# A change to a kernel

A Trainium2 kernel in Tile. Each change is traced through the code before it is run; then its result is given, and at the end why.

## The inputs

From the reference program:

~~~python
D_MODEL = 1024
BATCH = 1
SEQ = 1024
DEPTH = 2
DEC_BATCH = 8
DEC_SEQ = 1
PAST_LEN = 4096
PAGE_SIZE = 128
D_POOL = D_MODEL // 4
POOL_WINDOWS = (2, 4, 8, 16)
N_POOL_GROUPS = 4
POOL_GC = D_POOL // N_POOL_GROUPS
POOL_BUF = 15
D_SGU = D_MODEL // 4
CHUNK = 128
N_SGU_GROUPS = 4
SGU_GC = D_SGU // N_SGU_GROUPS
HEAD_DIM = 64
N_HEADS = (D_MODEL // 2) // HEAD_DIM
N_KV_HEADS = 2
Q_PER_KV = N_HEADS // N_KV_HEADS
D_ATTN = N_HEADS * HEAD_DIM
D_KV = N_KV_HEADS * HEAD_DIM
WINDOW = 128
BLOCK = 128
ROPE_THETA = 10000.0
N_BRANCHES = 3
SPLIT_SIZES = (D_POOL, D_POOL, D_SGU, D_SGU, D_SGU, D_ATTN, D_KV, D_KV, D_ATTN, N_BRANCHES * D_MODEL)
D_IN = 2 * D_POOL + 3 * D_SGU + 2 * D_ATTN + 2 * D_KV + N_BRANCHES * D_MODEL
V_OFF = 2 * D_POOL + 3 * D_SGU + D_ATTN + D_KV
ALPHA = (2.0 * DEPTH) ** 0.25
BETA = (8.0 * DEPTH) ** -0.25
LN_EPS = 1e-5
NEG_INF = -1e30
kernel_name = "hybrid_pool_sgu_swa_decoder_step"
_drawn_inputs = setup_inputs
def setup_inputs(seed: int = 0) -> dict:
    key = jax.random.key(seed)
    ks = jax.random.split(key, 20)
    f32 = jnp.float32
    nrm = lambda k, s: jax.random.normal(k, s, dtype=f32)
    w_in = nrm(ks[5], (DEPTH, D_MODEL, D_IN)) * D_MODEL ** -0.5
    w_in = w_in.at[:, :, V_OFF:V_OFF + D_KV].multiply(BETA)
    return {
        "x_prompt": nrm(ks[0], (BATCH, SEQ, D_MODEL)),
        "x_sample": nrm(ks[1], (DEC_BATCH, DEC_SEQ, D_MODEL)),
        "state_pool": nrm(ks[2], (DEPTH, DEC_BATCH, POOL_BUF, D_POOL)),
        "cache_k_win": nrm(ks[3], (DEPTH, DEC_BATCH, WINDOW, N_KV_HEADS, HEAD_DIM)),
        "cache_v_win": nrm(ks[4], (DEPTH, DEC_BATCH, WINDOW, N_KV_HEADS, HEAD_DIM)),
        "w_in": w_in,
        "b_gate": 0.02 * nrm(ks[6], (DEPTH, N_BRANCHES, D_MODEL)),
        "pool_w": nrm(ks[7], (DEPTH, N_POOL_GROUPS, POOL_GC, POOL_GC)) * POOL_GC ** -0.5,
        "pool_scale": 1.0 + 0.1 * nrm(ks[8], (DEPTH, D_POOL)),
        "sgu_ln_g": 1.0 + 0.1 * nrm(ks[9], (DEPTH, D_SGU)),
        "sgu_ln_b": 0.02 * nrm(ks[10], (DEPTH, D_SGU)),
        "sgu_w": nrm(ks[11], (DEPTH, N_SGU_GROUPS, CHUNK, CHUNK)) * CHUNK ** -0.5,
        "sgu_b": 1.0 + 0.1 * nrm(ks[12], (DEPTH, N_SGU_GROUPS, CHUNK)),
        "attn_sinks": 0.5 * nrm(ks[13], (DEPTH, N_HEADS)),
        "w_proj_a": nrm(ks[14], (DEPTH, D_POOL, D_MODEL)) * D_POOL ** -0.5 * BETA,
        "w_proj_b": nrm(ks[15], (DEPTH, D_SGU, D_MODEL)) * D_SGU ** -0.5 * BETA,
        "w_proj_c": nrm(ks[16], (DEPTH, D_ATTN, D_MODEL)) * D_ATTN ** -0.5 * BETA,
        "w_out": nrm(ks[17], (DEPTH, D_MODEL, D_MODEL)) * D_MODEL ** -0.5 * BETA,
        "ln_g": 1.0 + 0.1 * nrm(ks[18], (DEPTH, D_MODEL)),
        "ln_b": 0.02 * nrm(ks[19], (DEPTH, D_MODEL)),
    }
def setup_inputs(seed=0):
    import zlib
    import numpy as np
    out = dict(_drawn_inputs(seed))
    spreads = {}
    factors = {'b_gate': 8.0,
     'pool_scale': 8.0,
     'sgu_ln_b': 2.739,
     'sgu_b': 7.159,
     'attn_sinks': 33.448,
     'w_proj_c': 4.652}
    for name, (base, spread) in spreads.items():
        noise = np.random.default_rng([zlib.crc32(name.encode()), seed]).standard_normal(out[name].shape)
        drawn = base * np.exp(spread * noise) if base else spread * noise
        out[name] = __import__('jax').numpy.asarray(drawn.astype(out[name].dtype))
    for name, factor in factors.items():
        out[name] = (out[name] * factor).astype(out[name].dtype)
    return out
~~~

## The kernel

This version passes the check below. Parts that the changes do not touch are left out, as marked.

~~~python
from collections import deque
from contextlib import ExitStack
import concourse.bass as bass
import concourse.tile as tile
from concourse import mybir
from concourse._compat import with_exitstack
F32 = mybir.dt.float32
F32R = mybir.dt.float32r
AF = mybir.ActivationFunctionType
ALU = mybir.AluOpType
AX = mybir.AxisListType
PSUM = bass.MemoryType.PSUM
DRAM = bass.MemoryType.DRAM
L = 2
HT = 516
S = 1024
NB = 8
NS = 8
T = S + NS
DM = 1024
SEGS = ((0, 384), (384, 384), (768, 264))
ALPHA = 4.0 ** 0.25
EPS = 1e-5
class Jobs:
    def __init__(self):
        self.tick = 0
        self.lists = [deque(), deque(), deque(), deque()]
        self.pace = 1.45
        self.at = {}
        self.free = 0
    def add(self, which, run, key=None, after=()):
        self.lists[which].append((run, key, after))
    def mark(self, key):
        self.at[key] = self.tick
    def _run(self, q):
        run, key, _ = q.popleft()
        pe = run()
        if key is not None:
            self.mark(key)
        return pe is not False
    def _ready(self, q):
        return q and all(k in self.at and self.tick >= self.at[k] + lag for k, lag in q[0][2])
    def pump(self):
        self.tick += 1
        self._pump()
        if self._ready(self.lists[3]):
            self._run(self.lists[3])
    def _pump(self):
        for i in (0, 2, 1):
            q = self.lists[i]
            while self._ready(q):
                if i == 1 and self.tick < self.free:
                    break
                if self._run(q):
                    if i == 1:
                        self.free = max(self.free, self.tick - 1) + self.pace
                    return
    def need(self, key):
        if key in self.at:
            return
        q = next(q for q in self.lists if any(j[1] == key for j in q))
        while key not in self.at:
            for k, _ in q[0][2]:
                self.need(k)
            self._run(q)
class Feed:
    def __init__(self, nc, new, items):
        self.nc, self.new, self.items, self.raw = nc, new, deque(items), deque()
    def stage(self, n=1):
        for _ in range(n):
            if self.items:
                src = self.items.popleft()
                c = src.free_size()
                t = self.new()[:, 0:c]
                self.nc.sync.dma_start(out=t, in_=src)
                self.raw.append(t)
def split(nc, h, lo, raw, eng=None):
    nc.scalar.activation(h, raw, AF.Copy)
    (eng or nc.vector).tensor_tensor(lo, raw, h.bitcast(F32), op=ALU.subtract)
@with_exitstack
def trunk_kernel(
    ctx: ExitStack,
    tc: tile.TileContext,
    xb, xs, xp, xst, wA, wB, wS, wP, wO, lcol, lrow, kcT, ck, cv, hist, ln, tab, c_a, c_b,
    y_o, ys_o, spp_o, kp_o, vp_o, sps_o, ks_o, vs_o, cv_o,
):
    nc = tc.nc
    V, A, G, PE, SP = nc.vector, nc.scalar, nc.gpsimd, nc.tensor, nc.sync
    const = ctx.enter_context(tc.tile_pool(name="const", bufs=1))
    lay = ctx.enter_context(tc.tile_pool(name="lay", bufs=1))
    big = ctx.enter_context(tc.tile_pool(name="big", bufs=1))
    wrp = ctx.enter_context(tc.tile_pool(name="wrp", bufs=6))
    stp = ctx.enter_context(tc.tile_pool(name="stp", bufs=3))
    wlp = ctx.enter_context(tc.tile_pool(name="wlp", bufs=4))
    whp = ctx.enter_context(tc.tile_pool(name="whp", bufs=4))
    w2 = ctx.enter_context(tc.tile_pool(name="w2", bufs=4))
    app = ctx.enter_context(tc.tile_pool(name="app", bufs=4))
    sm = ctx.enter_context(tc.tile_pool(name="sm", bufs=4))
    acc = ctx.enter_context(tc.tile_pool(name="acc", bufs=4, space=PSUM))
    att = ctx.enter_context(tc.tile_pool(name="att", bufs=4, space=PSUM))
    drm = ctx.enter_context(tc.tile_pool(name="drm", bufs=1, space=DRAM))
    ctx.enter_context(tc.manual_schedule())
    def t_acc():
        return acc.tile([128, 512], F32, tag="acc", name="acc")
    def t_two():
        return t_acc(), t_acc()
    def t_att():
        return att.tile([128, 512], F32, tag="att", name="att")
    def t_w2():
        return w2.tile([128, HT], F32, tag="w2", name="w2")
    def t_ap():
        return app.tile([128, HT], F32, tag="ap", name="ap")
    def t_st(dt=F32):
        return stp.tile([128, HT], dt, tag="st", name="st")
    def t_sm(n, name, bufs=4):
        return sm.tile([128, n], F32, tag=name, name=name, bufs=bufs)
    def t_u(s, shape, dt=F32, name="u"):
        return big.tile([128] + shape, dt, tag=s, name=f"{name}{s}")
    def t_p(dt=F32R, name="p"):
        return big.tile([128, 4, T], dt, tag="p", name=name)
    XH = big.tile([128, 8, T], F32R, name="XH")
    XL = big.tile([128, 8, T], F32R, name="XL")
    XS = big.tile([128, 8, 40], F32R, name="XS")
    x2d = [drm.tile([128, DM], F32, name=f"x2d{b}") for b in range(NB)]
    x2d.append(drm.tile([NS, DM], F32, name="x2ds"))
    vnd = drm.tile([128, NB, 256], F32, name="vnd")
    vnsd = drm.tile([NS, 256], F32, name="vnsd")
    gd = [[drm.tile([128, T], F32, name=f"gd{i}{d}") for d in range(8)] for i in range(3)]
    def row_bcast(src, n, parts=128):
        return bass.AP(tensor=src.tensor, offset=src.offset, ap=[[0, parts], [1, n]])
    def blk(b):
        return slice(b * 128, b * 128 + 128) if b < NB else slice(S, T)
    def rows(b):
        return 128 if b < NB else NS
    def order():
        for l in range(L):
# ... lines 137 to 146 left out
    feed = Feed(nc, lambda: wrp.tile([128, 512], F32, tag="wr", name="wr"), order())
    todo, ready, cur = deque(), deque(), {}
    def entry(raw, stage=0):
        n = raw.free_size()
        h = whp.tile([128, 512], F32R, tag="wh", name="wh")
        lo = wlp.tile([128, 512], F32R, tag="wl", name="wl")
        split(nc, h[:, 0:n], lo[:, 0:n], raw)
        ready.append((h, lo))
        feed.stage(stage)
    def prep(n=1):
        for _ in range(n):
            if todo:
                todo.popleft()()
    def plan(l):
        for _ in range(10):
            todo.append(lambda: entry(feed.raw.popleft(), 1))
        sums = {}
        def first(p):
            a11, a21, a22, a12 = [feed.raw[i] for i in range(4)]
            s1, s2 = t_st(), t_st()
            G.tensor_tensor(s1[:, 0:512], a21, a22, op=ALU.add)
            G.tensor_tensor(s2[:, 0:512], s1[:, 0:512], a11, op=ALU.subtract)
            sums[p] = [s1[:, 0:512], s2[:, 0:512]]
        def second(p):
            raws = [feed.raw.popleft() for _ in range(4)]
            a11, a21, a22, a12 = raws
            s4 = t_st()
            G.tensor_tensor(s4[:, 0:512], a12, sums[p][1], op=ALU.subtract)
            G.tensor_tensor(a21, a11, a21, op=ALU.subtract)
            sums[p] += [a21, s4[:, 0:512], a22, a12]
            entry(a11, 1)
        def a22(p):
            entry(sums[p][4], 2)
            if p < 17:
                first(p + 1)
        for p in range(18):
            if p == 0:
                todo.append(lambda: (first(0), second(0)))
            else:
                todo.append(lambda p=p: second(p))
            todo.append(lambda p=p: entry(sums[p][1]))
            todo.append(lambda p=p: entry(sums[p][5]))
            todo.append(lambda p=p: entry(sums[p][2], 1))
            todo.append(lambda p=p: entry(sums[p][0]))
            todo.append(lambda p=p: a22(p))
            todo.append(lambda p=p: entry(sums.pop(p)[3]))
        for d in range(8):
            for _ in range(2):
                todo.append(lambda: entry(feed.raw.popleft(), 1))
            if d >= 4:
                todo.append(lambda: cur["w0"].prep())
    class Slices:
        def __init__(self, slots, cols=512):
            self.h, self.lo, self.slots, self.cols = {}, {}, slots, cols
        def prep(self, n=1):
            for _ in range(n):
                k, c = len(self.h), self.cols
                if k < 8:
                    if len(self.slots) == 4 and k == 0:
                        self.p = t_p(name="slp")
                    t = self.p[:, k] if len(self.slots) == 4 and k < 4 else t_u(self.slots[k % len(self.slots)], [T], F32R, "sl")
                    self.h[k], self.lo[k] = t[:, 0:c], t[:, 512:512 + c]
                    split(nc, self.h[k], self.lo[k], feed.raw.popleft())
                    feed.stage()
    ident = const.tile([128, 128], F32, name="ident")
    cb = const.tile([128, 428], F32, name="cb")
    mask = cb[:, 0:384]
    rc = cb[:, 384:416].rearrange("p (j t) -> p j t", j=2)
    iw = cb[:, 416:420]
    dm = cb[0:64, 420:428]
    mhalf = const.tile([128, 1], F32, name="mhalf")
    LC = {}
    def load_layer(l):
        c = LC[l]
        t = lay.tile([128, 1055], F32, name="lcol")
        SP.dma_start(out=t, in_=lcol[l])
        c["v"], c["skr"] = t[:, 0:30], t[0:64, 1054:1055]
        c["bs"] = t[:, 30:286].rearrange("p (j t) -> p j t", j=2)
        c["bd"] = t[:, 286:542].rearrange("p (j t) -> p j t", j=2)
        c["wT"] = t[:, 542:1054].rearrange("p (g t) -> p g t", g=4)
    def load_rows(l):
        c = LC[l] = {}
        r = lay.tile([128, 520], F32, name="lrow")
        SP.dma_start(out=r, in_=row_bcast(lrow[l], 520))
        c["sg"], c["sb"], c["sk"] = r[:, 0:256], r[:, 256:512], r[:, 512:520]
    def prep_layer(l):
        c = LC[l]
        c["skn"] = lay.tile([128, 8], F32, name="skn")
        V.tensor_scalar(c["skn"], c["sk"], -1.0, None, op0=ALU.mult)
        c["skrn"] = lay.tile([64, 1], F32, name="skrn")
        V.tensor_scalar(c["skrn"], c["skr"], -1.0, None, op0=ALU.mult)
        c["h"] = lay.tile([128, 26], F32, name="halves")
        V.tensor_scalar(c["h"], c["v"][:, 0:26], 0.5, None, op0=ALU.mult)
        for g in range(4):
            G.affine_select(c["wT"][:, g, :], c["wT"][:, g, :], pattern=[[1, 128]], base=0,
                            channel_multiplier=-1, compare_op=ALU.is_ge, fill=0.0)
    def load_ln(l):
        c = LC[l]
        t = [t_ap()[:, 0:512] for _ in range(4)]
        c["lng"], c["lnb"] = t[0:2], t[2:4]
        for i, t in enumerate(c["lng"] + c["lnb"]):
            SP.dma_start(out=t, in_=row_bcast(ln[l, i * 512:i * 512 + 512], 512))
    def rstd_of(mv, n, eps):
        V.tensor_scalar(mv[:n, 1:2], mv[:n, 1:2], eps, None, op0=ALU.add)
        G.tensor_tensor(mv[:n, 1:2], mv[:n, 1:2], mhalf[:n], op=ALU.pow)
    def mm_rows(b, w, jobs, late=False):
        p, n = t_acc(), w.cols
        if b < NB:
            terms = [[(XH, w.h[k], k), (XH, w.lo[k], k), (XL, w.h[k], k)] for k in range(8)]
            if late:
                terms = [t[0:2] for t in terms] + [t[2:3] for t in terms]
            for i, t in enumerate(terms):
                for j, (x, c, k) in enumerate(t):
                    PE.matmul(p[:, 0:n], x[:, k, blk(b)], c, start=(i == 0 and j == 0),
                              stop=(i == len(terms) - 1 and j == len(t) - 1))
                if i % 2:
                    jobs.pump()
            return p
        for k in range(8):
            for j, c in enumerate((w.h[k], w.lo[k])):
                PE.matmul(p[0:40, 0:n], XS[:, k, :], c, start=(k == 0 and j == 0), stop=(k == 7 and j == 1))
            if k % 2:
                jobs.pump()
        t = t_w2()
        A.activation(t[0:NS, 0:n], p[32:32 + NS, 0:n], AF.Copy)
        V.tensor_tensor(t[0:NS, 0:n], t[0:NS, 0:n], p[0:NS, 0:n], op=ALU.add)
        return t[:, 0:n]
    def stack_sample():
        A.activation(XS[:, :, 0:NS], XH[:, :, S:T].bitcast(F32), AF.Copy)
        V.tensor_copy(XS[:, :, 32:32 + NS], XL[:, :, S:T].bitcast(F32))
    class Layer:
        def __init__(self, l):
            self.l, self.c, self.jobs = l, LC[l], Jobs()
            self.s, self.pt, self.res, self.rr, self.row, self.y = [{} for _ in range(6)]
            self.late, self.step, self.out = deque(), 0, []
            self.jobs.pace = 2.8
            self.kT = t_u("u10", [T], F32, "kT")
            self.v = t_u("u11", [NB, 128], F32, "v")
            self.vs = lay.tile([NS, 128], F32, name="vs")
        def a0(self, b, w, late=False):
            self.a0_post(b, mm_rows(b, w, self.jobs, late))
        def a0_post(self, b, p):
            l, n, c = self.l, rows(b), self.c
            v_dst = self.v[:, b, :] if b < NB else self.vs
            vn_dst = t_w2()[:, 0:256]
            A.activation(v_dst[:n], p[:n, 0:128], AF.Copy)
            sv = t_sm(8, "sv", 3)
            st, mv = sv[:, 0:6], sv[:, 6:8]
            V.bn_stats(st[:n], p[:n, 128:384])
            V.bn_aggr(mv[:n], st[:n])
            rstd_of(mv, n, EPS)
            vn = vn_dst[:n]
            V.scalar_tensor_tensor(vn, p[:n, 128:384], mv[:n, 0:1], c["sg"][:n], op0=ALU.subtract, op1=ALU.mult)
            V.scalar_tensor_tensor(vn, vn, mv[:n, 1:2], c["sb"][:n], op0=ALU.mult, op1=ALU.add)
            self.send()
            if b < NB:
                self.out.append((vnd[:, b], vn_dst))
            if b == NB - 1:
                self.out.append((vp_o[l], v_dst))
            elif b == NB:
                self.out += [(vs_o[l, :, 127, :], self.vs), (cv_o[l], vn), (vnsd, vn)]
        def send(self):
            for dst, src in self.out:
                SP.dma_start(out=dst, in_=src)
            self.out = []
        def load_tab(self):
            self.tab = [t_u(f"u{6 + i}", [T], F32, "tab") for i in range(2)]
            for i in range(2):
                SP.dma_start(out=self.tab[i], in_=tab[i])
        def rope(self, j):
            w = ready.popleft(), ready.popleft()
            cos, sin = self.tab
            for s in range(3):
                p, e, n = self.unit(w, s)
                if s < 2 and len(ready) < 2:
                    prep()
                if s == 1:
                    self.send()
                dst, t = (self.kT if j == 0 else self.ycr[:, j - 1, :])[:, e], t_w2()
                for a in range(0, 128, 32):
                    b = a ^ 32
                    A.activation(t[a:a + 32, 0:n], p[b:b + 32], AF.Copy)
                V.tensor_tensor(dst, p, cos[:, e], op=ALU.mult)
                V.tensor_tensor(t[:, 0:n], t[:, 0:n], sin[:, e], op=ALU.mult)
                V.tensor_tensor(dst, dst, t[:, 0:n], op=ALU.add)
            if j == 0:
                G.tensor_copy(self.ke[:, :, 128], self.kT[:, S:T])
                self.jobs.mark("k")
                self.jobs.add(0, self.keys_out, None, [("k", 16)])
        def keys_out(self):
            l, ps, t = self.l, t_att(), t_w2()
            PE.transpose(ps[:, 0:128], self.kT[:, S - 128:S], ident)
            PE.transpose(ps[:NS, 128:256], self.kT[:, S:T], ident)
            A.activation(t[:, 0:128], ps[:, 0:128], AF.Copy)
            A.activation(t[:NS, 128:256], ps[:NS, 128:256], AF.Copy)
            A.dma_start(out=kp_o[l], in_=t[:, 0:128])
            A.dma_start(out=ks_o[l, :, 127, :], in_=t[:NS, 128:256])
        def open_p(self):
            self.ycr = t_p(F32, "yc")
        def load_sample(self):
            l = self.l
            self.ke = t_u("u4", [NS, 129], F32, "ke")
            self.vc = t_u("u5", [NS, 128], F32, "vc")
            SP.dma_start(out=self.ke[:, :, 0:128], in_=kcT[l])
            SP.dma_start(out=self.vc, in_=cv[l].rearrange("b s d -> s b d"))
            for s_out, s_in in ((ks_o, ck), (vs_o, cv)):
                SP.dma_start(out=s_out[l, :, 0:127, :], in_=s_in[l, :, 1:128, :])
        def open_m(self):
            smp = t_u("u8", [960], F32, "smp")
            self.qz, self.ss = smp[:, 0:576], smp[:, 576:960]
            G.memset(self.qz, 0.0)
        def fill_q(self):
            qd = self.qz.rearrange("p (a b) -> p a b", b=72)
            for kv in range(2):
                h = kv * 64
                A.activation(qd[h:h + 64, :, kv * 4:kv * 4 + 4], self.ycr[h:h + 64, :, S:T].rearrange("p g b -> p b g"),
                             AF.Copy, scale=-0.125)
            return False
        def att_keys(self, n):
            if n == 0:
                ks = [t_u(f"u{4 + kv}", [1024], F32R, "ks") for kv in range(2)]
                self.ks = [t[:, 0:768].rearrange("p (a s t) -> p a s t", a=2, s=3) for t in ks]
                self.qs = [t[:, 768:1024].rearrange("p (g t) -> p g t", g=2) for t in ks]
            for kv in range(2):
                h, o, ks = kv * 64, 64 - kv * 64, self.ks[kv][:, :, n % 3]
                src = self.kT[h:h + 64, blk(n)]
                for r in (h, o):
                    G.tensor_copy(ks[r:r + 64, 0], src)
                for r in (h, o):
                    G.tensor_tensor(ks[r:r + 64, 1], src, ks[h:h + 64, 0].bitcast(F32), op=ALU.subtract)
            return False
        def att_query(self, q):
            n, p, kv = q
            h, o, qs = kv * 64, 64 - kv * 64, self.qs[kv]
            src = self.ycr[h:h + 64, 2 * p:2 * p + 2, blk(n)]
            A.activation(qs[h:h + 64], src, AF.Copy, scale=-0.125)
            V.scalar_tensor_tensor(qs[o:o + 64], src, -0.125, qs[h:h + 64].bitcast(F32), op0=ALU.mult, op1=ALU.subtract)
            return False
        def att_sides(self, n):
            if n == 0:
                return (0,)
            return (n - 1, n) if n % 3 else (n, n - 1)
        def two(self, t):
            return t[:, 0:2], t[:, 2:4]
# ... lines 391 to 413 left out
        def att_norm(self, q):
            st, nm, su = self.s[q]
            w = 256 if q[0] else 128
            V.tensor_tensor(su, su, nm, op=ALU.add)
            V.reciprocal(su, su)
            for i in range(2):
                o = st[:, i * 256:i * 256 + w]
                V.tensor_scalar(o, o, su[:, i:i + 1], None, op0=ALU.mult)
            return False
        def att_tr(self, q):
            st = self.s.pop(q)[0]
            ps = t_att()
            w = 512 if q[0] else 256
            for side in range(2 if q[0] else 1):
                for i in range(2):
                    o = (side * 2 + i) * 128
                    PE.transpose(ps[:, o:o + 128], st[:, i * 256 + side * 128:i * 256 + side * 128 + 128], ident)
            t = self.pt[q] = t_ap()
            A.activation(t[:, 0:w], ps[:, 0:w], AF.Copy)
# ... lines 433 to 446 left out
        def queue_att(self):
            J = self.jobs
            qs = [(n, p, kv) for n in range(NB) for p in range(2) for kv in range(2)]
            def keys(n):
                J.add(1, lambda: self.att_keys(n), ("K", n), [("k", 5)])
            def query(q):
                if 0 < q[0] < NB - 1 and q[1:] == (0, 1):
                    keys(q[0] + 1)
                J.add(1, lambda: self.att_query(q), ("Q", q), [("rope", 3)])
            def sc(q):
                J.add(1, lambda: self.att_scores(q), ("S", q), [(("Q", q), 1), (("K", 1), 4)])
            def norm(q):
                J.add(1, lambda: self.att_norm(q), ("N", q), [(("S", q), 2)])
            def tr(q):
                n, p, kv = q
                J.add(1, lambda: self.att_tr(q), ("T", q), [(("N", q), 4 if q == qs[0] else 1)])
            def pv(q):
                n, p, kv = q
                if kv:
                    J.add(1, lambda: self.att_pv(n, p), ("P", n, p), [(("T", q), 1)])
# ... lines 467 to 499 left out
        def sample_tr(self):
            ps = t_att()
            PE.transpose(ps[:, 0:64], self.ss[:64, 0:128], ident[:64, :64])
            PE.transpose(ps[:NS, 64:128], self.ss[:64, 136:144], ident[:64, :64])
            V.tensor_copy(self.ss[:, 256:320], ps[:, 0:64])
            V.tensor_copy(self.ss[:NS, 320:384], ps[:NS, 64:128])
        def sample_pv(self):
            ps = t_att()
            PE.matmul(ps[:, 0:64], self.vs, self.ss[:NS, 320:384], start=True, stop=False)
            for b in range(NS):
                PE.matmul(ps[:, b * 8:b * 8 + 8], self.vc[:, b, :], self.ss[:, 256 + b * 8:264 + b * 8],
                          start=False, stop=(b == 7))
            pv = ps[:, 0:64].rearrange("p (b k g) -> p k g b", b=NS, k=2)
            for kv in range(2):
                h = kv * 64
                V.tensor_copy(self.ycr[h:h + 64, :, S:T], pv[h:h + 64, kv])
        def queue_sample(self):
            J = self.jobs
            J.add(0, self.fill_q, "qz", [("rope", 5)])
            J.add(0, self.sample_scores, "ss", [("qz", 3)])
            J.add(0, self.sample_tr, "st", [("ss", 4)])
            J.add(0, self.sample_pv, "sp", [("st", 4)])
        def unit(self, w, s):
            o, n = SEGS[s]
            p = t_acc()
            for k in range(8):
                (h, lo), c = w[k // 4], slice(k % 4 * 128, k % 4 * 128 + 128)
                for j, (a, b) in enumerate(((h, XH), (h, XL), (lo, XH))):
                    PE.matmul(p[:, 0:n], a[:, c], b[:, k, o:o + n], start=(k == 0 and j == 0), stop=(k == 7 and j == 2))
                if k % 2:
                    self.jobs.pump()
            return p[:, 0:n], slice(o, o + n), n
        def silu2(self, p, n, dst):
            t = t_w2()
            A.activation(t[:, 0:n], p, AF.Tanh, scale=0.5)
            V.scalar_tensor_tensor(dst, t[:, 0:n], 1.0, p, op0=ALU.add, op1=ALU.mult)
        def out_of(self, O, c, q, s):
            o = q * HT + s * 258
            return O[c][:, o:o + 258]
        def pair_xa(self):
            self.xa = O = [t_u(f"u{6 + j}", [T], F32, "xa") for j in range(2)]
            def use(c, q, s, p):
                if (c, q) == (0, 0):
                    A.activation(self.out_of(O, c, q, s), p, AF.Copy)
            self.pair(use, O)
            t = t_ap()
            SP.dma_start(out=t[:, 0:256], in_=hist[self.l])
            self.st = t[:, 0:256].rearrange("p (j b s) -> p j b s", j=2, b=NS)
            for j in range(2):
                self.pool_sums(j)
        def pair_z(self, us):
            O = [t_u(u, [T], F32, "zy") for u in us]
            self.pair(lambda c, q, s, p: self.silu2(p, 258, self.out_of(O, c, q, s)), O)
            return O
        def queue_mix(self):
            J = self.jobs
            for i in range(2):
                for s in range(3):
                    J.add(2, lambda i=i, s=s: self.pool_mix(i, s), ("mix", i, s), [(("mix", i, s - 1), 1) if s else (("pool", i), 3)])
        def load_vn(self):
# ... lines 560 to 565 left out
            J = self.jobs
# ... lines 567 to 571 left out
        def pair_u(self):
            O = [t_u(f"u{4 + j}", [T], F32, "uu") for j in range(2)]
            def use(c, q, s, p):
                d = self.out_of(self.yb, c, q, s)
                V.scalar_tensor_tensor(d, p, 0.5, d, op0=ALU.mult, op1=ALU.mult)
            self.pair(use, O)
        def fold(self, eng, r, k1, k0):
            (a, ao), (b, bo) = k1, k0
            eng.tensor_tensor(r, XH[:, a, ao:ao + HT].bitcast(F32), XH[:, b, bo:bo + HT].bitcast(F32), op=ALU.subtract)
            eng.tensor_tensor(r, r, XL[:, a, ao:ao + HT].bitcast(F32), op=ALU.add)
            eng.tensor_tensor(r, r, XL[:, b, bo:bo + HT].bitcast(F32), op=ALU.subtract)
# ... lines 583 to 585 left out
            def place(n, k):
                if k % 2 == 0:
                    o = {2: (4, 6), 3: (8, 9), 4: (0, 2)}[n]
                    o = [(x + k // 2 * (2 if n == 3 else 1)) for x in o]
                    self.T[n, k] = [t_u(f"x{x}", [2, HT], F32R, f"T{n}") for x in o]
                return [t[:, k % 2] for t in self.T[n, k - k % 2]]
# ... lines 592 to 607 left out
            def parts(n, k):
                split(nc, *place(n, k), raw[n, k] if n == 2 else raw.pop((n, k)))
                return False
            prev, gap, lag = [("x", 1)], 1 + self.l, 4
            def S_(n, k, lag, *at):
                nonlocal prev
                J.add(3, lambda: sums(n, k), ("T", n, k), prev + list(at))
                prev = [(("T", n, k), lag)]
            def P_(n, k):
                nonlocal prev
                J.add(3, lambda: parts(n, k), ("TT", n, k), prev)
                prev = [(("TT", n, k), gap)]
# ... lines 620 to 638 left out
        def t1_parts(self):
            for k in range(4):
                def part(k=k):
                    split(nc, XH[:, k, HT:T], XL[:, k, HT:T], self.t1.pop((1, k)))
                    return False
                self.jobs.add(3, part, ("T1", k))
        def pool_sums(self, j):
# ... lines 646 to 648 left out
            X, Y = [t_u(f"u{4 + 6 * j + i}", [T], F32, "pxy") for i in range(2)]
            tiles, n, J = [X, Y], 0, self.jobs
            def first():
                G.tensor_tensor(X[:, 1:S], x[:, 1:S], x[:, 0:S - 1], op=ALU.add)
                G.tensor_copy(X[:, 0:1], x[:, 0:1])
                return False
            def double(a, b, sh):
                G.tensor_tensor(b[:, sh:S], a[:, sh:S], a[:, 0:S - sh], op=ALU.add)
                G.tensor_copy(b[:, 0:sh], a[:, 0:sh])
                return False
# ... lines 659 to 672 left out
        def pool_widen(self, j, cur, nxt, sh, a, b):
            V.scalar_tensor_tensor(nxt[:, a:b], cur[:, a - sh:b - sh], iw[:, 2 + j:3 + j], cur[:, a:b], op0=ALU.mult, op1=ALU.add)
            if a == sh:
                V.tensor_copy(nxt[:, 0:sh], cur[:, 0:sh])
            return False
        def pool_mean(self, j, pl, a, b):
            x = self.xa[j]
            if a == 16:
                V.tensor_tensor(pl[:, 0:16], pl[:, 0:16], rc[:, j, :], op=ALU.mult)
                V.tensor_tensor(x[:, 0:16], pl[:, 0:16], x[:, 0:16], op=ALU.subtract)
            V.scalar_tensor_tensor(x[:, a:b], pl[:, a:b], iw[:, j:j + 1], x[:, a:b], op0=ALU.mult, op1=ALU.subtract)
            return False
        def pool_sample(self, j):
            l, x = self.l, self.xa[j]
            ss = t_sm(NS, "pss", 1)
            for h in range(2):
                w = 2 ** (2 * j + h + 1)
                V.tensor_reduce(ss[h * 64:h * 64 + 64], self.st[h * 64:h * 64 + 64, j, :, 16 - w:16], axis=AX.X, op=ALU.add)
            V.scalar_tensor_tensor(x[:, S:T], ss, iw[:, j:j + 1], x[:, S:T], op0=ALU.mult, op1=ALU.subtract)
            A.dma_start(out=sps_o[l, :, j], in_=self.st[:, j, :, 1:16])
            return False
        def pool_mix(self, j, s):
            o, n = SEGS[s]
            ps = t_att()
            PE.matmul(ps[:, 0:n], self.c["bd"][:, j, :], self.xa[j][:, o:o + n], start=True, stop=True)
            d = self.ya[j][:, o:o + n]
            V.scalar_tensor_tensor(d, ps[:, 0:n], self.c["h"][:, 24 + j:25 + j], d, op0=ALU.mult, op1=ALU.mult)
        def sgu(self, c, half):
            ps = t_att()
            for i in range(4):
                b = half * 4 + i
                for gg in range(2):
                    g = 2 * c + gg
                    PE.matmul(ps[gg * 64:gg * 64 + 64, i * 128:i * 128 + 128], self.vn[b][:, g * 64:g * 64 + 64],
                              self.c["wT"][:, g, :], start=True, stop=True)
            t = t_w2()[:, 0:512]
            bb = self.c["bs"][:, c, :].rearrange("p (o t) -> p o t", o=1).to_broadcast([128, 4, 128])
            V.tensor_tensor(t.rearrange("p (o t) -> p o t", o=4), ps.rearrange("p (o t) -> p o t", o=4), bb, op=ALU.add)
            d = self.yb[c][:, half * 512:half * 512 + 512]
            V.tensor_tensor(d, d, t, op=ALU.mult)
        def sgu_sample(self, c):
            ps = t_att()
            PE.transpose(ps[:, 0:NS], self.vns[:, c * 128:c * 128 + 128], ident[:NS, :NS])
            t = t_sm(NS, "sgs", 1)
            vv = self.c["v"]
            V.tensor_scalar(t, ps[:, 0:NS], vv[:, 26 + c:27 + c], vv[:, 28 + c:29 + c], op0=ALU.mult, op1=ALU.add)
            d = self.yb[c][:, S:T]
            V.tensor_tensor(d, d, t, op=ALU.mult)
        def quarter(self, n, k):
            if n in (2, 3, 4):
                return [t[:, k % 2] for t in self.T[n, k - k % 2]]
            r, o = {11: (0, 0), 21: (4, 0), 22: (4, HT), 1: (0, HT)}[n]
            return XH[:, r + k, o:o + HT], XL[:, r + k, o:o + HT]
        def product(self, n, ps, first):
            h, lo = ready.popleft()
            for k in range(4):
                c = slice(k * 128, k * 128 + 128)
                xh, xl = self.quarter(n, k)
                for j, (a, b) in enumerate(((h, xh), (h, xl), (lo, xh))):
                    for s in range(2):
                        PE.matmul(ps[s][:, 0:258], a[:, c], b[:, s * 258:s * 258 + 258],
                                  start=(first and k == 0 and j == 0), stop=(k == 3 and j == 2),
                                  skip_group_check=not first)
                    if k * 3 + j in (3, 7):
                        self.jobs.pump()
                    elif k * 3 + j in (1, 5) and len(ready) < 3:
                        prep()
        def pair(self, use, O, extra={}):
            def part(c, q, s):
                o = q * HT + s * 258
                return O[c][:, o:o + 258]
            def add(c, q, a, b):
                for s in range(2):
                    V.tensor_tensor(part(c, q, s), part(*a, s), b[s][:, 0:258], op=ALU.add)
            def out(c, q, p=None):
                for s in range(2):
                    use(c, q, s, p[s][:, 0:258] if p else part(c, q, s))
            pump = self.jobs.pump
            A_, B_ = t_two(), t_two()
            self.product(11, A_, True)
# ... lines 753 to 770 left out
            C_ = t_two()
# ... lines 772 to 787 left out
        def gates(self, i, d, extra={}):
            O = [t_u(s, [T], F32, "g") for s in (("u8", "u9") if d % 4 else ("u6", "u7"))]
            def use(c, q, s, p):
                o = O[c][:, q * HT + s * 258:q * HT + s * 258 + 258]
                A.activation(o, p, AF.Tanh, bias=self.c["h"][:, i * 8 + d + c:i * 8 + d + c + 1], scale=0.5)
                if s and (c, q) in ((1, 0), (0, 1)):
                    A.dma_start(out=gd[i][d + c], in_=O[c])
            self.pair(use, O, extra)
        def gate_c(self, j, extra={}):
            O = [t_u(s, [T], F32, "z") for s in (("u6", "u7") if j else ("u4", "u5"))]
            def use(c, q, s, p):
                e = slice(q * HT + s * 258, q * HT + s * 258 + 258)
                t, o, y = t_w2()[:, 0:258], O[c][:, e], self.ycr[:, j + c, e]
                A.activation(t, p, AF.Tanh, scale=0.5)
                V.scalar_tensor_tensor(o, t, 1.0, p, op0=ALU.add, op1=ALU.mult)
                V.scalar_tensor_tensor(y, o, 0.5, y, op0=ALU.mult, op1=ALU.mult)
            self.pair(use, O, extra)
        def split_y(self, j, eng=None):
            h, lo = [t_u(f"x{4 + 2 * j + i}", [T], F32R, "yh") for i in range(2)]
            split(nc, h, lo, (self.ya + self.yb)[j], eng)
            self.y[j] = (h, lo)
        def split_c(self, g, eng=None):
            h, lo = t_u(f"x{g}", [T], F32R, "ych"), t_u(("u8", "u9", "u10", "u11")[g], [T], F32R, "ycl")
            split(nc, h, lo, self.ycr[:, g, :], eng)
            self.y[4 + g] = (h, lo)
        def open_gates(self):
            steps = [(0, 0), (1, 0), (0, 1), (1, 1), (2, 0), (2, 1)]
            self.steps = steps + [(i, d) for d in range(2, 8) for i in range(3)]
            rest = [x for x in self.steps if x[0]]
            self.slot = {x: 1 + n % 2 for n, x in enumerate(rest)}
            self.next = dict(zip(rest, rest[2:]))
            self.g = {}
        def gate(self, i, d):
            n = self.slot[i, d] if i else d % 2 * 3
            if n not in self.g:
                self.g[n] = t_u(("u4", "u5", "u6", "u7")[n], [T], F32, "gl")
            return self.g[n]
        def load_gate(self, i, d, q):
            if d < 8:
                e = slice(q * HT, q * HT + HT)
                SP.dma_start(out=self.gate(i, d)[:, e], in_=gd[i][d][:, e])
        def merged(self, d, q, m):
            e = slice(q * HT, q * HT + HT)
            split(nc, XH[:, d, e], XL[:, d, e], m)
            self.load_gate(0, d + 2, q)
        def project(self):
            for x, (i, d) in enumerate(self.steps):
                last = d == 7
                if i == 0 or i == 2:
                    w = ready.popleft()
                m, t = self.gate(0, d), self.gate(i, d)
                ks = ((0, 1), (2, 3), (4, 5, 6, 7))[i]
                for q in range(2):
                    ps = t_two() if q else (t_att(), t_att())
                    for k in ks:
                        (h, lo), c = w, slice(k % 4 * 128, k % 4 * 128 + 128)
                        yh, yl = self.y[k]
                        for j, (a, b) in enumerate(((h, yh), (h, yl), (lo, yh))):
                            for s in range(2):
                                o = q * HT + s * 258
                                PE.matmul(ps[s][:, 0:258], a[:, c], b[:, o:o + 258],
                                          start=(k == ks[0] and j == 0), stop=(k == ks[-1] and j == 2))
                    e = slice(q * HT, q * HT + HT)
                    for s in range(2):
                        g = t[:, q * HT + s * 258:q * HT + s * 258 + 258]
                        V.scalar_tensor_tensor(g, g, 1.0, ps[s][:, 0:258], op0=ALU.add, op1=ALU.mult)
                    if i:
                        (V if last else G).tensor_tensor(m[:, e], m[:, e], t[:, e], op=ALU.add)
                        if (i, d) in self.next:
                            self.load_gate(*self.next[i, d], q)
                    if self.late and self.late[0][0] <= self.step:
                        self.late.popleft()[1]()
                    self.step += 1
                    if i == 2:
                        self.late.append((self.step + 1, lambda d=d, q=q, m=m[:, e]: self.merged(d, q, m)))
                    if (i < 2 and q) or (i == 2 and not q and d >= 3):
                        prep()
                if x < 3:
                    self.split_c((1, 3, 2)[x])
                if x == 0:
                    for q in range(2):
                        self.load_gate(0, 1, q)
                if i == 1 and last:
                    prep(len(todo))
                    cur["w0"].prep(4)
            while self.late:
                self.late.popleft()[1]()
            stack_sample()
        def d_load(self, b, h):
            n = rows(b)
            x = self.res[b, h] = t_w2()
            if self.l:
                src = x2d[b]
            else:
                src = xp[blk(b)] if b < NB else xst
            SP.dma_start(out=x[:n, 0:512], in_=src[:, h * 512:h * 512 + 512])
        def d_mm(self, b, h, w):
            n = rows(b)
            x = self.res.pop((b, h))
            p = mm_rows(b, w, self.jobs)
            if h == 0:
                if b < NB:
                    t = t_u(("u11", "u10", "u4", "u5", "x0", "x1", "x2", "x3")[b], [T], F32, "rr")
                    self.row[b] = [t[:, 0:512], t[:, 512:1024]]
                else:
                    self.row[b] = [whp.tile([128, 512], F32, tag="wh", name="rs") for _ in range(2)]
                self.rr[b] = t_sm(16, "rr", 9)
            r = self.row[b][h]
            V.scalar_tensor_tensor(r[:n], x[:n, 0:512], 2 * ALPHA, p[:n], op0=ALU.mult, op1=ALU.add)
            V.bn_stats(self.rr[b][:n, h * 6:h * 6 + 6], r[:n])
        def d_ln(self, b):
            n, c = rows(b), self.c
            rw = self.row[b]
            st, mv = self.rr[b][:, 0:12], self.rr[b][:, 12:14]
            V.bn_aggr(mv[:n], st[:n])
            rstd_of(mv, n, 4 * EPS)
            g, be = c["lng"], c["lnb"]
            if self.l == L - 1 and b == NB - 1:
                for h in range(2):
                    r = rw[h]
                    V.scalar_tensor_tensor(r, r, mv[:, 0:1], g[h], op0=ALU.subtract, op1=ALU.mult)
                for h in range(2):
                    r = rw[h]
                    V.scalar_tensor_tensor(r, r, mv[:, 1:2], be[h], op0=ALU.mult, op1=ALU.add)
                return
            for h in range(2):
                r = rw[h][:n]
                V.tensor_scalar(r, r, mv[:n, 0:1], mv[:n, 1:2], op0=ALU.subtract, op1=ALU.mult)
            for h in range(2):
                r = rw[h][:n]
                V.tensor_tensor(r, r, g[h][:n], op=ALU.mult)
                G.tensor_tensor(r, r, be[h][:n], op=ALU.add)
        def d_out(self, b):
            n = rows(b)
            dst = (y_o[blk(b)] if b < NB else ys_o) if self.l else x2d[b]
            for h in range(2):
                A.dma_start(out=dst[:, h * 512:h * 512 + 512], in_=self.row[b][h][:n])
        def d_tr(self, b):
            rw = self.row[b]
            if b < NB:
                pss = []
                for h in range(2):
                    ps = t_att()
                    pss.append(ps)
                    for i in range(4):
                        PE.transpose(ps[:, i * 128:i * 128 + 128], rw[h][:, i * 128:i * 128 + 128], ident)
                for h in range(2):
                    e = (slice(0, 128), slice(4 * h, 4 * h + 4), blk(b))
                    split(nc, XH[e], XL[e], pss[h].rearrange("p (k t) -> p k t", k=4))
            else:
                ps = t_att()
                for k in range(8):
                    c = (k % 4) * 128
                    PE.transpose(ps[:, k * NS:k * NS + NS], rw[k // 4][:NS, c:c + 128], ident[:NS, :NS])
                split(nc, XH[:, :, S:T], XL[:, :, S:T], ps[:, 0:8 * NS].rearrange("p (k t) -> p k t", k=8))
                stack_sample()
    xraw = {}
    def load_x(b, ks=slice(0, 8)):
        if b not in xraw:
            t = t_u(f"x{b if b < 4 else b + 4}" if b < NB else "u8", [T], F32, "x")
            xraw[b] = t[:, 0:8 * rows(b)].rearrange("p (k t) -> p k t", k=8)
        (A if b in (3, 5, 7) else SP).dma_start(out=xraw[b][:, ks], in_=xb[b][:, ks] if b < NB else xs[:, ks])
    def split_x(b, ks=slice(0, 8)):
        split(nc, XH[:, ks, blk(b)], XL[:, ks, blk(b)], xraw[b][:, ks])
        if b == NB:
            stack_sample()
    WA = ("x4", "x5", "x6", "x7")
    WO = ("x8", "x9", "x10", "x11", "u6", "u7", "u8", "u9")
    lo_k, hi_k = slice(0, 4), slice(4, 8)
    plan(0)
    load_x(0, lo_k)
    feed.stage(2)
    load_x(0, hi_k)
    feed.stage(4)
    load_x(1, lo_k)
    load_x(1, hi_k)
    w0 = Slices(WA, 384)
    split_x(0, lo_k)
    w0.prep(2)
    SP.dma_start(out=ident, in_=c_a)
    for b in range(2, NB + 1):
        load_x(b)
        if b == 2:
            load_rows(0)
    load_layer(0)
    SP.dma_start(out=cb, in_=c_b)
    V.memset(mhalf, -0.5)
    V.memset(XS.bitcast(F32), 0.0)
    split_x(0, hi_k)
    w0.prep(6)
    order_d = [0, 1, 2, 8, 3, 4, 5, 6, 7]
    left = []
    for l in range(L):
        y = Layer(l)
        J = y.jobs
        y.queue_folds()
        for b in range(NB + 1):
            if l == 0 and b == 0:
                split_x(1, lo_k)
                split_x(1, hi_k)
            elif l == 0 and b < NB:
                for a in {1: (2,), 2: (3, 4), 3: (5, 6), 4: (7,), 5: (8,)}.get(b, ()):
                    split_x(a)
            y.a0(b, w0, l == 0 and b == 1)
            if l == 0 and b == 7:
                prep_layer(0)
            if left:
                left.pop(0)()
                if not left:
                    J.mark("x")
            if l == 0 and b == 5:
                J.mark("x")
            if b in (3, 4, 6, 7):
                prep()
            if b == 6:
                y.load_tab()
        J.mark("wA")
        y.load_sample()
        y.open_p()
        for j in range(5):
            y.rope(j)
            if j == 3:
                y.open_m()
            if j == 0:
                y.queue_att()
        J.mark("rope")
        for n in (3, 2, 4):
            for k in range(4):
                J.need(("TT", n, k))
        y.t1_parts()
        y.queue_sample()
        for i in range(3):
            for d in range(0, 8, 2):
                if (i, d) == (0, 2):
                    J.need("sp")
                y.gates(i, d, {3: lambda: J.need(("T1", 3))} if (i, d) == (0, 0) else {})
        J.need(("P", NB - 1, 1))
        y.pair_xa()
        y.ya = y.pair_z(("u8", "u9"))
# ... lines 1027 to 1040 left out
        for q in range(2):
            y.load_gate(1, 1, q)
        cur["w0"] = w0 = Slices(WA)
        y.project()
        load_ln(l)
# ... lines 1046 to 1050 left out
        seq = [(b, h) for h in range(2) for b in order_d]
        for i, (b, h) in enumerate(seq):
            y.d_mm(b, h, w1 if h else w0)
            if i + 2 < len(seq):
                y.d_load(*seq[i + 2])
            if h == 0:
                w1.prep()
            if i == 8 and l + 1 < L:
                w0 = Slices(WA, 384)
                load_rows(l + 1)
                load_layer(l + 1)
            if h:
# ... lines 1063 to 1068 left out
                if l + 1 < L:
                    w0.prep()
                    if j == 6:
                        prep_layer(l + 1)
        if l + 1 < L:
            def fin(b, y=y):
                y.d_tr(b)
                y.d_out(b)
# ... lines 1077 to 1080 left out
_INS = ("xb", "xs", "xp", "xst", "wA", "wB", "wS", "wP", "wO", "lcol", "lrow", "kcT", "ck", "cv", "hist", "ln",
        "tab", "c_a", "c_b")
_OUTS = ((S, DM), (NS, DM), (L, 128, 2, 15), (L, 128, 128), (L, 128, 128), (L, 128, 2, NS, 15),
         (L, NS, 128, 128), (L, NS, 128, 128), (L, NS, 256))
def _constants(np):
    f = np.float32
    inv = np.power(f(10000.0), -np.arange(32, dtype=f) / f(32)).astype(f)
    pos = np.concatenate([np.arange(S), np.full(NS, 4096)]).astype(f)
    ang = (pos[:, None] * inv).astype(f).T
    sin = np.sin(ang)
    tab = np.stack([np.tile(np.cos(ang), (4, 1)), np.tile(np.concatenate([-sin, sin]), (2, 1))])
    win = np.array([2, 4, 8, 16])
    wp = np.stack([np.repeat(win[0:2], 64), np.repeat(win[2:4], 64)], 1)
    cnt = np.minimum(np.arange(16)[None, None, :] + 1, wp[:, :, None])
    up = np.repeat([0.0, 1.0], 64)
    i, j = np.arange(128)[:, None], np.arange(128)[None, :]
    own, before = np.where(j <= i, 0.0, 1e30), np.where(j >= i, 0.0, 1e30)
    dm = np.zeros((128, NS))
    dm[:64] = np.repeat(np.eye(NS), 8, 0)
    c_b = np.concatenate([own, before, own, (1.0 / cnt).reshape(128, 32), 1.0 / wp, up[:, None], up[:, None], dm], 1)
    return {"tab": tab.astype(f), "c_a": np.eye(128, dtype=f), "c_b": c_b.astype(f)}
def kernel(**inputs):
    import numpy as np
# ... lines 1104 to 1108 left out
    xst = x["x_sample"].reshape(NS, DM)
    d["xb"] = xp.reshape(NB, 128, 8, 128).transpose(0, 3, 2, 1)
    d["xs"] = xst.reshape(NS, 8, 128).transpose(2, 1, 0)
    d["xp"], d["xst"] = xp, xst
    w = x["w_in"]
# ... lines 1114 to 1126 left out
    def halves(v):
        return v.reshape(L, 2, 128).transpose(0, 2, 1)
    f = np.float32
    bd = np.zeros((L, 128, 2, 128), f)
    for g in range(4):
        h = slice((g % 2) * 64, (g % 2) * 64 + 64)
        bd[:, h, g // 2, h] = x["pool_w"][:, g]
    skr = np.zeros((L, 128, 1), f)
    skr[:, :64, 0] = np.tile(x["attn_sinks"], (1, NS))
# ... lines 1136 to 1144 left out
    d["kcT"] = d["ck"].transpose(0, 3, 1, 2)
    st = np.zeros((L, 128, 2, NS, 16), f)
    st[..., :15] = x["state_pool"].reshape(L, NS, 15, 2, 128).transpose(0, 4, 3, 1, 2)
    d["hist"] = st.reshape(L, 128, 256)
    d["ln"] = np.concatenate([x["ln_g"], x["ln_b"]], 1)
    nc = _bacc.Bacc("TRN2", target_bir_lowering=False, num_devices=1, dynamic_dma_scratch_size=128)
    arrays, args = {}, []
    for n in _INS:
        a = np.ascontiguousarray(d[n])
        arrays[f"in_{n}_dram"] = a
        args.append(nc.dram_tensor(f"in_{n}_dram", a.shape, mybir.dt.from_np(a.dtype), kind="ExternalInput").ap())
    for i, shape in enumerate(_OUTS):
        args.append(nc.dram_tensor(f"out_{i}_dram", shape, F32, kind="ExternalOutput").ap())
# ... lines 1158 to 1161 left out
    y, ys, spp, kp, vp, sps, ks, vs, cvn = o
# ... lines 1163 to 1174 left out
~~~

## The check

Each version is built for the chip and then run in the instruction-level simulator with its race detector on. The run must end, and the outputs must be finite and agree with the reference within bounds. A version can fail by a data race, a semaphore race, a deadlock, NaN or inf, wrong values, a read of memory that it has not written, or a refusal by the build. The simulator fills memory that was never written with NaN and refuses most reads of bytes that still belong to an earlier tile. Tile gives a tile its slot at its first write; tiles of one tag take their slots in the order in which the code first writes them, while other ready work may be reordered; a deadlock over slots is found when the kernel is built.

## Change 1, to the kernel above

~~~diff
--- before.py
+++ after.py
@@ -66,12 +66,12 @@
 class Feed:
     def __init__(self, nc, new, items):
         self.nc, self.new, self.items, self.raw = nc, new, deque(items), deque()
-    def stage(self, n=1):
+    def stage(self, n=1, new=None):
         for _ in range(n):
             if self.items:
                 src = self.items.popleft()
                 c = src.free_size()
-                t = self.new()[:, 0:c]
+                t = (new or self.new)()[:, 0:c]
                 self.nc.sync.dma_start(out=t, in_=src)
                 self.raw.append(t)
 def split(nc, h, lo, raw, eng=None):
@@ -946,7 +946,7 @@
         if b not in xraw:
             t = t_u(f"x{b if b < 4 else b + 4}" if b < NB else "u8", [T], F32, "x")
             xraw[b] = t[:, 0:8 * rows(b)].rearrange("p (k t) -> p k t", k=8)
-        (A if b in (3, 5, 7) else SP).dma_start(out=xraw[b][:, ks], in_=xb[b][:, ks] if b < NB else xs[:, ks])
+        SP.dma_start(out=xraw[b][:, ks], in_=xb[b][:, ks] if b < NB else xs[:, ks])
     def split_x(b, ks=slice(0, 8)):
         split(nc, XH[:, ks, blk(b)], XL[:, ks, blk(b)], xraw[b][:, ks])
         if b == NB:
@@ -959,22 +959,23 @@
     feed.stage(2)
     load_x(0, hi_k)
     feed.stage(4)
+    feed.stage(2, t_st)
     load_x(1, lo_k)
     load_x(1, hi_k)
     w0 = Slices(WA, 384)
     split_x(0, lo_k)
-    w0.prep(2)
-    SP.dma_start(out=ident, in_=c_a)
+    w0.prep(4)
     for b in range(2, NB + 1):
         load_x(b)
         if b == 2:
             load_rows(0)
     load_layer(0)
+    SP.dma_start(out=ident, in_=c_a)
     SP.dma_start(out=cb, in_=c_b)
+    split_x(0, hi_k)
+    w0.prep(4)
     V.memset(mhalf, -0.5)
     V.memset(XS.bitcast(F32), 0.0)
-    split_x(0, hi_k)
-    w0.prep(6)
     order_d = [0, 1, 2, 8, 3, 4, 5, 6, 7]
     left = []
     for l in range(L):
~~~

### Trace

1. Hunks in order.
 - `stage(self, n=1, new=None)`: a staged tile may come from another allocator.
 - `load_x`: blocks 3, 5 and 7 move from the ACT queue to SP.
 - `feed.stage(2, t_st)` is added after `feed.stage(4)`: two more weight slices, in tag `st` (3 slots of [128, 516] F32).
 - `w0.prep(2)`/`w0.prep(6)` becomes `prep(4)`/`prep(4)`.
 - The `ident` load moves behind `load_layer(0)`.
 - `split_x(0, hi_k)` and the second prep move ahead of the two memsets.

2. Are the new operands legal? `t_st()[:, 0:c]` is an F32 SBUF tile 516 wide, and `c` is at most 512 for the weight slots it replaces. `sync.dma_start` into SBUF is ordinary, and no SBUF is added because tag `st` already exists. Legal.

3. Is `ident` written before use? Its first printed readers are `keys_out` and the attention transposes, inside the layer loop. The SP load is still emitted before that loop. `mhalf` is read in `rstd_of`, and `XS` in `mm_rows` at b=8 after `stack_sample`; both memsets still precede the layer loop. `split_x(0, hi_k)` reads an x0 half loaded before the preps. This closes.

4. Does moving `load_x` to SP matter? Destinations are distinct tags (`x0`..`x3`, `x8`..`x11`, `u8`), and `split_x(b)` still comes later. Only issue time changes.

5. Count the feed. Before: 2+4 = 6 staged, tag `wr` has `bufs=6`, and every `w0.prep` pops one item and stages one, so at most six unread `wr` tiles exist. Now items 0..5 sit in `wr`, items 6 and 7 in `st`, and `raw` is 8 long.
 - prep k=0 pops item 0 and stages item 8 into the slot of item 0.
 - prep k=3 pops item 3 and stages item 11.
 - prep k=5 pops item 5 and stages item 13. `wr` now holds 8..13, all unread.
 - prep k=6 pops item 6, an `st` tile, so no `wr` slot is freed; yet `feed.stage()` takes its default `self.new` and asks for a seventh `wr` tile, item 14. It needs the slot of item 8.
 - prep k=7 does the same for item 15, which needs the slot of item 9.

6. Who frees items 8 and 9? The eight slices are done, so the next pops are `entry(feed.raw.popleft(), 1)` from `plan`. They run through `prep()` under `if b in (3, 4, 6, 7)`: item 8 after `y.a0(3, ...)`, item 9 after `y.a0(4, ...)`. Both readers are emitted after the DMA that waits for them.

7. Is that only a delay? The kernel runs under `tc.manual_schedule()`, so emitted order is taken per queue. SP carries: item 14, item 15, then the stores of `self.out` from `send()`: `vnd[:, 0]` at b=1, `vnd[:, 1]` at b=2, `vnd[:, 2]` at b=3. Each `a0_post` takes `vn_dst = t_w2()`, tag `w2`, 4 slots.
 - b=0..3 fill the four slots with no release needed.
 - After b=3, `split` of item 8 runs and item 14 may go.
 - SP then stands at item 15, waiting for item 9.
 - b=4 asks for a fifth `w2` tile, in the slot of b=0. That slot is freed by the store `vnd[:, 0]`, which is queued on SP behind item 15.
 - The DVE writes `vn` at b=4 before the `split` of item 9, whose `(eng or nc.vector).tensor_tensor(lo, raw, ...)` is on the same DVE queue. The Trainium skill's tensor engine page gives DVE a strict FIFO.

8. The cycle: item 15's DMA waits for DVE to read item 9; DVE waits at `vn` of b=4 for `vnd[:, 0]`; that store waits behind item 15 on SP. `queue_folds` and `order` are partly left out, but neither adds a `wr` slot.

9. Does a reordering of ready work break it? Data alone leaves a way out: the store could pass item 15. The code asks for a manual order, so that exit is doubtful, but it leaves some chance of passing.

10. Could `st` itself clash? Items 6 and 7 are popped and read by preps 6 and 7, before `first(0)` takes `s1, s2` from the tag. This closes.

11. The two extra tiles are borrowed from `st`, but their replacements are charged to `wr`, which is overcommitted by two. The expected failure is a slot cycle, most likely reported by the build; no race or wrong value would come before it.

Verdict before the run: it deadlocks (chance of passing: 10 in 100).

### Result

The version deadlocked.

~~~text
DeadlockException: Deadlock detected!
Tile wr_217 (needed by I-218, InstDMACopy from kernel.py::75) is waiting for a slot of tag 'wr' (without tag= or offset=, a tile's tag is its name) of pool 'wrp' (bufs=6); all of that tag's slots are held by wr_167, wr_171, wr_175, wr_202, wr_207, wr_212.
Tile w2_410 (needed by I-417, InstTensorScalarPtr from kernel.py::299) is waiting for a slot of tag 'w2' (without tag= or offset=, a tile's tag is its name) of pool 'w2' (bufs=4); all of that tag's slots are held by w2_253, w2_289, w2_328, w2_367.
If the tiles on a line above must be live at the same time, raise bufs= for their tag or give some of them another tag.
  line 1159, in kernel: with tile.TileContext(nc) as tc:
~~~

## Trying a fix

Steps 5, 7 and 8 found it. wr_217 is item 15, held off by items 9 to 14 (wr_167 to wr_212); w2_410 is vn at b=4, held off by w2_253 to w2_367. Preps 6 and 7 must stage nothing, since their pops free only st slots.

~~~diff
--- before.py
+++ after.py
@@ -199,5 +199,5 @@
         def __init__(self, slots, cols=512):
             self.h, self.lo, self.slots, self.cols = {}, {}, slots, cols
-        def prep(self, n=1):
+        def prep(self, n=1, stage=1):
             for _ in range(n):
                 k, c = len(self.h), self.cols
@@ -208,5 +208,5 @@
                     self.h[k], self.lo[k] = t[:, 0:c], t[:, 512:512 + c]
                     split(nc, self.h[k], self.lo[k], feed.raw.popleft())
-                    feed.stage()
+                    feed.stage(stage)
     ident = const.tile([128, 128], F32, name="ident")
     cb = const.tile([128, 428], F32, name="cb")
@@ -974,5 +974,6 @@
     SP.dma_start(out=cb, in_=c_b)
     split_x(0, hi_k)
-    w0.prep(4)
+    w0.prep(2)
+    w0.prep(2, 0)
     V.memset(mhalf, -0.5)
     V.memset(XS.bitcast(F32), 0.0)
~~~

Preps 0 to 5 stage items 8 to 13 into the slots of items 0 to 5; preps 6 and 7 stage nothing. Six unread wr tiles then remain, as before the change, so item 14 is staged only when item 8 is popped. Both st tiles are read before first(0) takes any, and no space is added. The SP loads of items 8 to 14 take slots that earlier splits free. A small risk lies in left-out lines or a second fault hidden by this one. Chance of passing: 93 in 100.

The patched version passed the check.

The pass confirms that the deadlock is gone on the checker, not on a chip, where the patched version was not run. It cures the fault. The refills at preps 6 and 7 are given up, so the lookahead of eight falls back to six there; no other printed place needs mending. "must stage nothing" is too strong: those refills could go to `st`, if later pops of them staged nothing in `wr`. That variant was not run, and left-out lines may take `st` tiles as well.

## Why change 1 failed

The rule comes from the code and the message: under `tc.manual_schedule()`, a load that is the first write of its tile needs a free slot of its own tag before later work in that queue's order can proceed. Before the change, every pop in `w0.prep` and in the first ten entries of `plan` freed a `wr` slot, so the one load that followed it found a slot and at most six were unread, which is the `bufs=6` of that tag.

On a chip. The build stops while the instructions are being ordered, so no program exists and nothing reaches a chip.

The trace in hindsight. The forecast was right; steps 5, 7 and 8 decided it, and they hold. Step 9's doubt, whether the store could pass the blocked load, is settled: the build found a deadlock. Steps 7 and 8 rest on the manual order of SP, which the message supports without naming the stores. Step 8 set aside the left-out `queue_folds` and `order`; the six holders listed agree with its count, and the patched version passed with both untouched.

To carry over. When a prefetch borrows slots from a second tag, check whether a pop of a borrowed tile stages a replacement in the first tag. If it does, check that the read which frees a slot for that replacement does not itself wait on work behind the load in its queue, such as a store that frees a slot of another tag.
